# A change to a kernel

A Trainium2 kernel in raw Bass. Each change is traced through the code before it is run; then its result is given, and at the end why.

## The inputs

From the reference program:

~~~python
D_MODEL = 1024
BATCH = 1
SEQ = 256
DEPTH = 4
N_MIXERS = 3
N_A = (DEPTH + 2) // 3
N_B = (DEPTH + 1) // 3
N_C = DEPTH // 3
EPS = 1e-6
GM_CHUNK = 128
GM_GROUPS = 8
GM_INNER = 2 * D_MODEL
GM_GROUP_DIM = GM_INNER // GM_GROUPS
MLA_HEADS = 8
MLA_Q_RANK = D_MODEL // 4
MLA_KV_RANK = D_MODEL // 8
MLA_NOPE = 128
MLA_ROPE = 64
MLA_V = 128
ROPE_THETA = 10000.0
ATTN_BLOCK = 128
HG_HEADS = 8
HG_DK = 128
HG_DV = D_MODEL // HG_HEADS
HG_CHUNK = 64
FF_DIM = 2816
CONV_W = 3
DEPTH_2 = 2
D_MIX = D_MODEL
GROUP_DIM = 64
W_A = D_MIX // 4
W_SSD = D_MIX // 2
W_CONF = D_MIX - W_A - W_SSD
A_CONV = 3
SSD_HEAD_DIM = 64
SSD_HEADS = W_SSD // SSD_HEAD_DIM
SSD_GROUPS = 2
SSD_STATE = 128
SSD_CONV = 4
SSD_CHUNK = 128
SSD_XBC = W_SSD + 2 * SSD_GROUPS * SSD_STATE
CONF_KERNEL = 31
IN_COLS = 3 * W_A + W_SSD + SSD_XBC + SSD_HEADS + 2 * W_CONF
D_FF = ((8 * D_MODEL // 3 + 127) // 128) * 128
N_EXPERTS = 8
TOP_K = 2
D_FF_EXPERT = 7 * D_MODEL // 2
MOE_BLOCK = 128
EPS_2 = 1e-5
def setup_inputs(seed=0):
    out = dict(first_inputs(seed))
    for name, value in second_inputs(seed + 1).items():
        if name != "x":
            out[name + "_2"] = value
    return out
def setup_inputs(seed=0):
    import zlib
    import numpy as np
    out = dict(_drawn_inputs(seed))
    spreads = {}
    factors = {'conf_ln_g_2': 3.507,
     'conf_ln_b_2': 4.223,
     'norm_final_2': 8.125,
     'mla_q_norm_g': 3.006,
     'ssd_norm_w_2': 3.172,
     'norm_ffn_2': 2.934}
    for name, (base, spread) in spreads.items():
        noise = np.random.default_rng([zlib.crc32(name.encode()), seed]).standard_normal(out[name].shape)
        drawn = base * np.exp(spread * noise) if base else spread * noise
        out[name] = __import__('jax').numpy.asarray(drawn.astype(out[name].dtype))
    for name, factor in factors.items():
        out[name] = (out[name] * factor).astype(out[name].dtype)
    return out
~~~

## The kernel

This version passes the check below. Parts that the changes do not touch are left out, as marked.

~~~python
from contextlib import ExitStack
import concourse.bass as bass
from concourse import mybir
import numpy as np
F32 = mybir.dt.float32
I32 = mybir.dt.int32
ALU = mybir.AluOpType
ACT = mybir.ActivationFunctionType
AX_X = mybir.AxisListType.X
P = 128
TOK = 256
D = 1024
KD = D // P
DEPTH, DEPTH_2 = 4, 2
EPS, EPS_2 = 1e-6, 1e-5
FF = 2816
KF = FF // P
# ... lines 18 to 54 left out
LEVELS = [128, 64, 32, 16, 8, 4, 2, 1]
# ... lines 56 to 58 left out
ADA_TILES = 6 * D // P
ADA_FIRST = 16
ADA_RING = 4
ADA_DEEP = 8
ADA_MIXER = ADA_TILES // 2
FIRST_PARTS = [(0, 2), (2, 4), (4, 6), (6, 7), (7, 8)]
SLABS = {
    "gm_in": (2 * GM_INNER // 256, 16), "gm_out": (8, 16),
    "mla_a": (2, 16), "mla_qb": (2, 12), "mla_kvb": (1, 16), "mla_o": (4, 16),
    "hg_in": (16, 16), "hg_o": (4, 16), "ff_up": (KF, 16), "ff_down": (9, 16), "ff_last": (4, KF // 2),
    "hy_in": (11, 16), "hy_out": (4, 16), "sw_up": (KF, 16), "sw_down": (9, 16), "sw_last": (4, KF // 2),
# ... lines 70 to 84 left out
class ExpertCounts:
    def __init__(self):
# ... lines 87 to 89 left out
        for step in [None] + list(expert_order()) + ["end"]:
            if step not in (None, "end"):
# ... lines 92 to 94 left out
                if c != "down":
                    self.made[step], self.parts[step] = made, parts
                    self.bank_made[step] = [bank.get(u, 0) for u in range(units_of(r))]
# ... lines 98 to 101 left out
            jobs = {None: [("gather", 0)], "end": [("scatter", LAST_BATCH)]}.get(step) or SIDE.get(step, [])
            for kind, which in jobs:
                banks = {"gather": [6, 7][:(units_of(which) + 1) // 2], "flip": [6], "scatter": [7, 6, 7, 6]}[kind]
                for part, b in enumerate(banks):
                    self.number[kind, which, part] = n
                    self.needs[kind, which, part] = held.get(b, 0)
# ... lines 108 to 110 left out
def program_order(stages):
    out = []
    for kind, i in stages:
# ... lines 114 to 119 left out
        elif kind == "ffn":
            out += [("ff_up", i), ("ff_down", i), ("ff_last", i)]
        elif kind == "hybrid":
            out += [("hy_in", i), ("hy_out", i)]
        elif kind == "swiglu":
            out += [("sw_up", 0), ("sw_down", 0), ("sw_last", 0)]
# ... lines 126 to 128 left out
STAGES = [("ada", 0), ("gmlp", 0), ("ffn", 0), ("mla", 1), ("ffn", 1), ("hgrn", 2), ("ffn", 2),
          ("gmlp", 3), ("ffn", 3), ("final_1", 0),
          ("hybrid", 0), ("swiglu", 0), ("hybrid", 1), ("moe", 1), ("final_2", 0)]
def column_layout():
    at, n = {}, 0
    for name, cols in [
        ("ada_b", DEPTH * 48), ("mix_g", DEPTH * KD), ("ffn_g", DEPTH * KD),
        ("gm_ln_g", 2 * KG), ("gm_ln_b", 2 * KG), ("q_norm", 2), ("kv_norm", 1), ("hg_lb", DEPTH * KD),
        ("hg_norm", 1), ("ff_conv", DEPTH * KF * 8), ("final_g", KD), ("norm_mix_2", 2 * KD),
# ... lines 138 to 141 left out
    ]:
        at[name] = n
        n += cols
    return at, n
COL, NCOL = column_layout()
CONST = {"ident": 0, "ones": P, "mean": 3 * P, "tri": 4 * P, "mask": 5 * P, "neg": 13 * P, "sel": 14 * P,
         "iota": 22 * P, "prior": 23 * P, "expert": 23 * P + 8, "base": 23 * P + 16,
         "nth": 23 * P + 16 + len(MORE), "fold": 23 * P + 16 + 2 * len(MORE),
         "first": 24 * P + 16 + 2 * len(MORE)}
NCONST = 24 * P + 16 + 2 * len(MORE) + EXPERTS
CONST_FIRST = 5 * P
# ... lines 153 to 161 stand in the diff
FOLD_DOWN = [(6, 7), (4, 5), (0, 1)]
GM_PAIRS = [(4, 5), (6, 7), (0, 1)]
GM_PARTS = [(0, 4), (4, 8)]
GM_SEVENS = range(3, GM_GROUPS + 1)
UP_TILES = [m for m in range(1, KF - 1) if m % 5 in (1, 2, 4)]
DOWN_TILES = {2: 2, 4: 2, 5: 2, 7: 2, 8: 4}
PAIR = KD // 2 * P
def runs(numbers):
# ... lines 170 to 184 stand in the diff
        if m in UP_SEVENS["ff_up", layer]:
            order.append(m)
        if m and m - 1 not in UP_SEVENS["ff_up", layer]:
            order.append(m - 1)
    return {m: n + 1 for n, m in enumerate(order)}
def gm_banks(j, m):
    return up_banks(m) if j and m <= GM_GROUPS else ((m - 1) % 4, None) if j else (m % 4, None)
class Count:
    def __init__(self, sem):
        self.sem = sem
# ... lines 195 to 201 left out
    def wait(self, eng, n=1):
        self.seen[eng] = self.seen.get(eng, 0) + n
        eng.wait_ge(self.sem, self.seen[eng])
    def now(self, eng):
        return self.seen.get(eng, 0)
    def skip(self, eng, n):
        self.seen[eng] = self.seen.get(eng, 0) + n
def build(nc, ins, out, stages=STAGES):
    order = program_order(stages)
    first_slab, n = {}, 0
    for sec in order:
        first_slab[sec] = n
        n += SLABS[sec[0]][0]
    with ExitStack() as ctx:
# ... lines 216 to 221 left out
        HT = sb("HT", [P, 2 * KD, TOK])
# ... lines 223 to 227 left out
        S = sb("S", [P, 2, TOK])
# ... lines 229 to 238 left out
        mod = sb("mod", [P, DEPTH * 48])
# ... lines 240 to 271 left out
        ada_ready = [sem(f"ada_ready{n}") for n in range(ADA_DEEP)]
# ... lines 273 to 276 left out
        slab_done = sem("slab_done")
        pe_done = Count(sem("pe_done"))
        free_act = sem("free_act")
        free_dve = sem("free_dve")
# ... lines 281 to 284 left out
        dve_act = Count(sem("dve_act"))
        dve_pe = Count(sem("dve_pe"))
        h_ready = Count(sem("h_ready"))
# ... lines 288 to 356 left out
        def norm_of(kind, i):
# ... lines 358 to 360 left out
            if kind in ("hybrid", "swiglu", "moe"):
                return fresh, None, COL["norm_mix_2" if kind == "hybrid" else "norm_ffn_2"] + i * KD, None, None
            m = i * 48 + (24 if kind == "ffn" else 0)
            return fresh, m, COL["ffn_g" if kind == "ffn" else "mix_g"] + i * KD, m + KD, m + 2 * KD
        def early(kind, i):
            return kind in ("gmlp", "ffn", "mla", "hgrn", "hybrid", "swiglu") and (kind, i) != ("gmlp", 0)
        def run(do):
            for kind, i in stages:
                if kind == "final_1":
                    do["two_norms"]()
                elif kind != "ada" and (kind, i) != ("hybrid", 0):
# ... lines 372 to 375 left out
        ada_late = [B[:, 4 * n:4 * n + 4, :].rearrange("p a t -> p (a t)") for n in range(ADA_DEEP)]
        ada_mixer = [first_slot[:, D * n:D * (n + 1)] for n in range(ADA_RING)]
        ada_places, ada_loads, ada_users = {}, {}, {}
        for tile in range(ADA_FIRST, DEPTH * ADA_TILES):
            layer, t = divmod(tile, ADA_TILES)
            if layer == 0:
                b, buf, ready = ("early", tile % ADA_RING), ada_early[tile % ADA_RING], ada_ready[tile % ADA_RING]
            elif t < ADA_MIXER:
                b, buf, ready = ("late", t % ADA_DEEP), ada_late[t % ADA_DEEP], ada_ready[t % ADA_DEEP]
            elif layer == 1 and t % ADA_DEEP >= ADA_RING:
# ... lines 386 to 388 left out
            ada_loads[ready] = ada_loads.get(ready, 0) + 1
            ada_places[tile] = buf, ready, 16 * ada_loads[ready], ada_users.get(b)
# ... lines 391 to 442 left out
        A4 = A[:, 0:KF, :].rearrange("p (k j) (t c) -> p k j t c", j=2, t=2)
        conv = vec[:, COL["ff_conv"]:COL["ff_conv"] + DEPTH * KF * 8]
        conv = conv.rearrange("p (l m h c) -> p l m h c", l=DEPTH, m=KF, h=2, c=4)
# ... lines 446 to 460 left out
        def batch_at(r):
            return sum(RANK_UNITS[q] for q in BATCHES[batch_of[r]] if q < r)
# ... lines 463 to 470 left out
        def slots_before(r, c):
            if isinstance(r, int):
                return counts.slot[r, c]
            return r * SLOTS + (UP_SLOTS if c == "down" else sum(n for n, _ in UP_CHUNKS[:c]))
# ... lines 475 to 483 left out
        early_loads = len(early_guest) + sum(len(parts) for parts in early_parts.values())
        def turn_of(n):
            return n - sum(n > q for q in GUESTS)
# ... lines 487 to 489 left out
        def guest(n, lo, hi):
            parts = guest_parts[n] + (early_guest if n == GUESTS[1] else [])
            at, _, part = next(p for p in parts if p[0] <= lo and hi <= p[1])
            return part[:, lo - at:hi - at]
# ... lines 494 to 505 left out
        h_total = KD * sum(kind not in ("ada", "final_1", "moe") for kind, _ in stages)
        block = ctx.enter_context(nc.Block())
        def bank_uses(name):
            n = SLABS[name][0]
            who = {"gm_in": "act", "mla_a": "act", "mla_qb": "act", "mla_kvb": "act", "hg_in": "act"}.get(name, "dve")
            banks = {"gm_out": 4, "ff_down": 3, "ff_last": 1, "sw_down": 3, "sw_last": 1, "mla_qb": 6}.get(name, n)
            return banks, who
        before, total = {}, dict(freed)
        for sec in order:
            before[sec] = dict(total)
# ... lines 516 to 525 left out
        before["moe"] = total
        slabs_before_moe = n
        @block.sync
        def _(sp):
# ... lines 530 to 548 left out
            for name, use in order:
# ... lines 550 to 553 left out
                if (name, use) == ("hy_in", 1):
                    sp.wait_ge(ada_used, DEPTH * ADA_TILES)
# ... lines 556 to 596 left out
            def slots(r, c, e):
                at = slots_before(r, c)
                first, count = (UP_SLOTS, DOWN_SLOTS) if c == "down" else (sum(n for n, _ in UP_CHUNKS[:c]), UP_CHUNKS[c][0])
                for j in range(count):
                    n = first + j
                    b = turn_of(at + j) % BUFFERS if isinstance(r, int) else loop_buffer(n)
                    if not isinstance(r, int):
                        sp.wait_ge(moe_used, at + (j - LOOP_BUFFERS + 1))
                    elif at + j in GUESTS:
                        continue
                    elif at + j > GUESTS[-1]:
                        sp.wait_ge(moe_used, held_before(at + j) + 1)
                    elif at + j == 0:
                        continue
                    elif at + j == 4:
# ... lines 612 to 614 left out
                    elif at + j == 5:
                        sp.wait_ge(slab_done, last_out + pair_free[ring_order[0]])
                    elif at + j == 6:
                        sp.wait_ge(slab_done, slabs_before_moe)
                    elif at + j == 7:
# ... lines 620 to 627 left out
                    elif isinstance(r, int) and at + j in late_parts:
                        lo, hi = late_parts[at + j]
# ... lines 630 to 646 left out
            h_ready.wait(sp, h_total - KD)
            for m in range(4):
                h_ready.wait(sp, 2)
# ... lines 650 to 652 left out
        def _(pool):
            def add_pair(layer, m):
                g = first_slab["ff_up", layer] + m
                pool.wait_ge(w_ready[g % RING], 16 * (g // RING))
                pool.dma_start(ring[:, g % RING, 2 * PAIR:3 * PAIR], ins["w_ff_up"][layer * KF + m, :, 0:PAIR],
                               accum_op=ALU.add).then_inc(pair_added[g % RING], 16)
            pool.wait_ge(slab_done, RING)
            for n in range(ADA_FIRST, DEPTH * ADA_TILES):
                buf, ready, _, user = ada_places[n]
# ... lines 662 to 668 stand in the diff
                if layer and t in (0, ADA_MIXER):
                    pool.wait_ge(ada_used, n)
                elif user is not None:
                    pool.wait_ge(ada_used, user + 1)
# ... lines 673 to 679 stand in the diff
            mm = nc.tensor.matmul
            def slab_wait(g, r=0):
                pe.wait_ge(w_ready[g % RING], r * 16 + 16 * (g // RING))
            def banks_back(sec):
                pe.wait_ge(free_act, before[sec]["act"])
                pe.wait_ge(free_dve, before[sec]["dve"])
            def bank_wait(sec, m, r=0):
                _, who = bank_uses(sec[0])
                pe.wait_ge({"act": free_act, "dve": free_dve}[who], r + (before[sec][who] + m - 3))
# ... lines 689 to 694 left out
            def pair_as_made(bank, slot):
                for j in range(2):
                    for k in range(KD):
                        if j == 0:
                            h_ready.wait(pe)
# ... lines 700 to 744 left out
            def gemm_deep(sec, src, kt, per_tile, tile_wait):
# ... lines 746 to 748 left out
                for m in range(4):
                    if m >= 2:
                        pe.wait_ge(free_dve, before[sec]["dve"] + m - 1)
# ... lines 752 to 764 left out
            def sevens(g, banks, sums, values, summed, lo, hi, count, wait_values, by_token=False):
# ... lines 766 to 771 left out
                for n, (bank, at, stationary, kind, moving) in enumerate(jobs):
# ... lines 773 to 776 left out
                    for k in range(lo, hi):
                        a, b = stationary[:, kind, k - lo, :], moving(k)
                        last = mm(bank[:, at * P:(at + 1) * P], b if by_token else a, a if by_token else b,
                                  start=(n in (0, 2) and k == 0), stop=(n in (6, 5) and k == count - 1))
                last.then_inc(slab_done, 1)
            def sevens_folded(g, banks, sums, values, summed, wait_values):
                (x, y), z, w = [ps[b] for b in banks], ps[FOLD_THIRD], seven_w(g)
                def product(bank, at, stationary, kind, moving, start=False):
                    for k in range(KD // 2):
                        last = mm(bank[:, at * P:(at + 1) * P], stationary[:, kind, k, :], moving(k),
# ... lines 787 to 797 left out
                product(y, 1, w, 3, lambda k: summed(3, k))
                product(y, 0, w, 1, lambda k: values[:, k, 1, 0, :])
                part_copied.wait(pe)
                product(x, 0, sums, 0, lambda k: summed(0, k)).then_inc(slab_done, 1)
            def gemm_up_folded(i):
                sec = ("ff_up", i)
                g0, frees = first_slab[sec], fold_frees(i)
# ... lines 805 to 812 stand in the diff
                        pair_as_made(bank, g % RING).then_inc(slab_done, 1)
                    else:
                        pair(bank, g % RING, H).then_inc(slab_done, 1)
            def gemm_seven(sec, part_wait):
                g0 = first_slab[sec]
                pairs = FOLD_DOWN if sec[0] == "ff_down" else UP_PAIRS
                for m in range(3):
                    pe.wait_ge(free_dve, before[sec]["dve"] + (0 if m and sec[0] == "ff_down" else m - 3))
# ... lines 821 to 826 left out
            def gemm_up(sec):
                g0 = first_slab[sec]
                for t in range(1, KF):
# ... lines 830 to 832 left out
                    if t in UP_SEVENS[sec]:
                        sevens(g, up_banks(t), up_s[t % 2], H4, lambda n, k: up_t[:, n, k, :], 0, KD // 2, KD // 2, t == UP_SEVENS[sec][0])
# ... lines 835 to 838 left out
            def gemm_last(sec, src, before_banks):
                g0 = first_slab[sec]
                pe.wait_ge(free_dve, before_banks)
                for j in range(2):
                    for part in range(2):
                        g = g0 + 2 * j + part
                        slab_wait(g)
                        for k in range(PAIRS):
                            kk = part * PAIRS + k
                            last = mm(ps[2 + j][:, 0:TOK], ring[:, g % RING, k * P:(k + 1) * P], src[:, kk, :],
                                      start=(kk == 0), stop=(kk == KF - 1))
                        last.then_inc(slab_done, 1)
            def gemm_out(sec, src, tile_wait=None):
                g0 = first_slab[sec]
                for m in range(4):
# ... lines 854 to 856 left out
                    elif tile_wait is not None:
                        pe.wait_ge(free_act, before[sec]["act"] - 3 + m)
# ... lines 859 to 868 left out
            def keep_busy(bank, n):
                for _ in range(n):
# ... lines 871 to 895 left out
            def norm(kind, i):
                _, shift, _, _, _ = norm_of(kind, i)
                if kind == "moe":
# ... lines 899 to 919 left out
            def gmlp(i):
                j = i // 3
                sec, g0 = ("gm_in", j), first_slab[("gm_in", j)]
                if i == 0:
                    banks_back(sec)
                    for k in range(KD):
                        for n, (lo, _) in enumerate(FIRST_PARTS):
                            if k == lo:
                                pe.wait_ge(w_first[n], 16)
                        h_ready.wait(pe)
# ... lines 930 to 937 left out
                for m in range(1 if i else RING, GM_GROUPS + 1):
# ... lines 939 to 945 left out
                    for t in range(2):
                        for k in range(KD):
                            if i and m == 1 and t == 0:
                                h_ready.wait(pe)
# ... lines 950 to 960 left out
                for m in range(GM_GROUPS + 1, 2 * GM_GROUPS):
# ... lines 962 to 964 left out
                    if i and m == GM_GROUPS + 2:
                        pe.wait_ge(free_act, before[sec]["act"] + GM_GROUPS + 1)
# ... lines 967 to 1002 left out
            def ffn(i):
                gemm_up_folded(i)
                gemm_seven(("ff_down", i), lambda lo, hi: g_ready.wait(pe, 2 * (hi - lo)))
                gemm_last(("ff_last", i), A, before[("ff_down", i)]["dve"] + 1)
            def swiglu(_):
                gemm_up(("sw_up", 0))
                plain = UP_SEVENS["sw_up", 0][0]
                def part_wait(lo, hi):
                    if lo == 0:
                        pe.wait_ge(free_dve, before[("sw_up", 0)]["dve"] + plain)
                    g_ready.wait(pe, 2 * (hi - lo) - (0 if lo else plain))
                gemm_seven(("sw_down", 0), part_wait)
                gemm_last(("sw_last", 0), A, before[("sw_down", 0)]["dve"] + 1)
            def mla(i):
# ... lines 1017 to 1021 left out
                pe.wait_ge(free_act, before[("mla_a", 0)]["act"] + 1)
# ... lines 1023 to 1045 left out
                for b in range(4):
                    pe.wait_ge(free_act, before[("mla_qb", 0)]["act"] + 3 + b)
# ... lines 1048 to 1052 left out
                for b in range(4):
                    if b == 3:
                        pe.wait_ge(free_dve, before[sec]["dve"] + 1)
# ... lines 1056 to 1082 left out
                pe.wait_ge(free_act, before[("mla_o", 0)]["act"] - 4)
                pe.wait_ge(free_dve, before[("mla_kvb", 0)]["dve"] + 4)
                for h in range(3):
                    scores(h)
                pe.wait_ge(free_act, before[("mla_o", 0)]["act"])
# ... lines 1088 to 1095 left out
            def hgrn(i):
# ... lines 1097 to 1116 left out
                def products(n):
                    if n < 0:
                        pe.wait_ge(free_act, before[sec]["act"] + 8)
# ... lines 1120 to 1166 left out
            def hybrid(i):
                sec, g0 = ("hy_in", i), first_slab[("hy_in", i)]
                a0, d0 = before[sec]["act"], before[sec]["dve"]
                def half(t, j):
                    if j == 0:
                        slab_wait(g0 + t)
                        if 4 <= t < 10:
                            pe.wait_ge(free_dve, d0 + max(t - 4, 1))
                        elif t == 10:
                            pe.wait_ge(free_act, a0 + 1)
                    for k in range(KD):
                        if t == 1 and j == 0:
                            h_ready.wait(pe)
# ... lines 1180 to 1253 left out
                for n in range(2, 22):
                    half(n // 2, n % 2)
                    for part in behind.get(n, []):
                        part()
                sec, g0 = ("hy_out", i), first_slab[("hy_out", i)]
                pe.wait_ge(free_act, before[sec]["act"])
                for m in range(4):
                    slab_wait(g0 + m)
                    if m == 1:
                        pe.wait_ge(free_dve, before[sec]["dve"])
# ... lines 1264 to 1276 left out
            def moe(_):
# ... lines 1278 to 1285 left out
                banks_back("moe")
# ... lines 1287 to 1303 left out
                def slot_ready(r, n):
                    if isinstance(r, int):
                        turn = turn_of(n)
                        if n == GUESTS[0]:
                            pe.wait_ge(guest_ready, 16 * sum(len(parts) for parts in guest_parts.values()))
# ... lines 1309 to 1367 left out
                def side(step):
                    for kind, which in SIDE.get(step, []):
                        {"gather": gather, "flip": flip, "scatter": scatter}[kind](which)
                def up(r, c):
# ... lines 1372 to 1375 left out
                    n = sum(k for k, _ in UP_CHUNKS[:c]) if loop else counts.slot[r, c]
# ... lines 1377 to 1458 left out
            run({"norm": norm, "two_norms": two_norms, "ada": lambda _: None, "gmlp": gmlp, "ffn": ffn, "mla": mla, "hgrn": hgrn,
                 "hybrid": hybrid, "swiglu": swiglu, "moe": moe})
        @block.scalar
        def _(act):
# ... lines 1463 to 1493 left out
            def norm(kind, i):
                _, shift, _, _, _ = norm_of(kind, i)
# ... lines 1496 to 1499 left out
                af(small[:, 24:26], ps[{"moe": 5, "final_2": 3}.get(kind, 6)][:, 0:2], ACT.Sqrt, bias=eps[:, 0:1] if shift is not None else eps[:, 1:2])\
                    .then_inc(root_done.tick(), 1)
                if (kind, i) == ("gmlp", 0):
                    dve_act.wait(act)
                    for k in range(KD):
# ... lines 1505 to 1509 left out
                        af(H[:, k, :], T[:, k, :], ACT.Identity, bias=mod[:, k:k + 1], scale=acol[:, k:k + 1])\
                            .then_inc(h_ready.sem, 1)
                elif shift is not None:
                    for k in range(KD):
                        dve_act.wait(act)
                        af(H[:, k, :], T[:, k, :], ACT.Identity, bias=mod[:, shift + k:shift + k + 1])\
                            .then_inc(h_ready.sem, 1)
# ... lines 1517 to 1521 left out
            def ada(_):
# ... lines 1523 to 1563 left out
            def ffn(i):
                sec = ("ff_up", i)
                g0 = first_slab[sec]
                f0 = before[sec]["dve"]
                frees = fold_frees(i)
# ... lines 1569 to 1578 left out
                def centre(m):
                    if m in UP_SEVENS[sec]:
                        act.wait_ge(free_dve, f0 + frees[m])
# ... lines 1582 to 1588 left out
                    if m >= 4:
                        act.wait_ge(g_ready.sem, i * KF + (m - 3))
                    else:
                        act.wait_ge(free_dve, f0)
                    for half in range(2):
                        c = COL["ff_conv"] + i * KF * 8 + m * 8 + half * 4
# ... lines 1595 to 1597 left out
                def silu(m):
                    if m in UP_SEVENS[sec]:
                        taps_made.wait(act)
                    else:
                        act.wait_ge(free_dve, f0 + frees[m])
                    af(C[:, m % 4, 0, :], C[:, m % 4, 0, :], ACT.Silu).then_inc(silu_done.sem, 1)
                for m in range(KF + 2):
                    if m in UP_SEVENS[sec]:
                        copies(m)
                    if 1 <= m <= KF:
# ... lines 1608 to 1614 left out
            def swiglu(_):
                g0 = first_slab[("sw_up", 0)]
                y0_made.wait(act)
                af(C[:, 0, 0, :], S[:, 0, :], ACT.Silu).then_inc(silu_done.sem, 1)
                for m in range(1, KF):
                    if m in UP_SEVENS["sw_up", 0]:
# ... lines 1621 to 1626 left out
            def mla(_):
# ... lines 1628 to 1687 left out
            def hgrn(_):
# ... lines 1689 to 1756 left out
                act.wait_ge(free_act, before[("hg_in", 0)]["act"] + 14)
# ... lines 1758 to 1768 left out
            def hybrid(i):
                sec, g0 = ("hy_in", i), first_slab[("hy_in", i)]
                d0 = before[sec]["dve"]
# ... lines 1772 to 1803 left out
                act.wait_ge(free_dve, d0 + 3)
# ... lines 1805 to 1814 left out
                act.wait_ge(free_dve, d0 + 5)
# ... lines 1816 to 1833 left out
            def moe(_):
# ... lines 1835 to 1851 left out
                def rows(r):
                    nu, loop = units_of(r), not isinstance(r, int)
                    bank0, at = (4, 0) if loop else (y_bank[r], batch_at(r))
# ... lines 1855 to 1858 left out
                    for g in range(4):
                        for u in range(1 if loop else nu):
                            ins = af(dst[(at + u) * UNIT:(at + u + 1) * UNIT, g * TOK:(g + 1) * TOK],
# ... lines 1862 to 1881 left out
            run({"norm": norm, "two_norms": two_norms, "ada": ada, "gmlp": gmlp, "ffn": ffn, "mla": mla, "hgrn": hgrn,
                 "hybrid": hybrid, "swiglu": swiglu, "moe": moe})
        @block.vector
        def _(dve):
            tt, ts, stt = nc.vector.tensor_tensor, nc.vector.tensor_scalar, nc.vector.scalar_tensor_tensor
            mixer_tiles = [0] * DEPTH
# ... lines 1888 to 1911 left out
            def u_tiles(nxt, k, n):
                for t in range(k, k + n):
                    if nxt[0] == "final_1":
                        col = V("norm_mix_2", t)
                    else:
                        _, shift, gain, _, _ = norm_of(*nxt)
# ... lines 1918 to 1920 left out
            def next_columns(nxt):
                _, shift, gain, scale, _ = norm_of(*nxt)
# ... lines 1923 to 1941 left out
            def sums_of_weights(g, sums, n):
                dve.wait_ge(w_ready[g % RING], 16 * (g // RING))
                w, sums = seven_w(g)[:, :, 0:n, :], sums[:, :, 0:n, :]
                tt(sums[:, 2], w[:, 0], w[:, 2], ALU.subtract)
                step(tt(sums[:, 0], w[:, 2], w[:, 3], ALU.add))
                step(tt(sums[:, 1], sums[:, 0], w[:, 0], ALU.subtract))
                tt(sums[:, 3], w[:, 1], sums[:, 1], ALU.subtract).then_inc(weights_summed.tick(), 1)
# ... lines 1949 to 1955 stand in the diff
                    dve.wait_ge(pair_added[g % RING], 16 * additions(first_slab, layer, m))
                step(tt(sums[:, 1], w[:, 2], w[:, 3], ALU.add))
                tt(sums[:, 0], sums[:, 1], w[:, 0], ALU.subtract)
                tt(sums[:, 3], w[:, 1], sums[:, 1], ALU.add).then_inc(weights_summed.tick(), 1)
            def gm_weight_sums(j, n):
                g = first_slab["gm_out", j] + n
                if n > 1:
# ... lines 1963 to 1969 left out
                sums_of_weights(g, seven_s[n % 2], hi - lo)
            def up_weight_sums(sec, m):
                if m in UP_SEVENS[sec]:
                    g = first_slab[sec] + m
                    dve.wait_ge(slab_done, g - 1)
                    if sec[0] == "ff_up":
                        sums_on_pair(sec[1], m, up_s[m % 2])
# ... lines 1977 to 1984 stand in the diff
            def together(banks, first, second, scratch):
                x, y = ps[banks[0]], ps[banks[1]]
                one, u, uu = scratch[:, 0:P], scratch[:, P:TOK], scratch[:, TOK:2 * TOK]
                def two(ap):
                    return ap.rearrange("p (o t) -> p o t", o=1).to_broadcast([P, 2, P])
                step(nc.vector.tensor_copy(one, x[:, 0:P]))
                tt(first[:, 0, :], one, x[:, P:2 * P], ALU.add)
# ... lines 1992 to 1999 left out
            def up_together(sec, m, first, second):
# ... lines 2001 to 2003 left out
                nc.vector.memset(small[:, 44:45], 0.0).then_inc(free_dve, 1)
            def up_folded(i, m, out):
                (x, y), add = [ps[b] for b in fold_banks(m)], folded[m % 2]
                dve.wait_ge(slab_done, first_slab["ff_up", i] + m + 1)
                tt(halves(out)[:, :, 0:P], halves(add[:, 0:TOK]), halves(y[:, 0:TOK]), ALU.add)
                tt(halves(out)[:, :, P:TOK], halves(add[:, TOK:2 * TOK]),
                   x[:, 0:P].rearrange("p (o t) -> p o t", o=1).to_broadcast([P, 2, P]), ALU.add).then_inc(free_dve, 1)
            def residual(sec, per_bank, gated, nxt, between=lambda m: None, gain=None, seven=None, pairs=UP_PAIRS):
# ... lines 2012 to 2028 left out
                to = squares_c if nxt[0] == "moe" else T
                ahead = nxt[0] in ("final_1", "moe") or early(*nxt)
                for m in range(3):
# ... lines 2032 to 2034 left out
                    add(m, 2 * m, 2, seven_out(m, pairs) if seven else bank).then_inc(free_dve, 1)
                    dve.wait_ge(free_dve, before[sec]["dve"] + m + 1)
# ... lines 2037 to 2042 left out
                if ahead:
                    if nxt[0] != "final_1":
# ... lines 2045 to 2061 left out
                add(3, 7, 1, ps[3] if seven else ps[7]).then_inc(free_dve, 1)
                dve.wait_ge(free_dve, before[sec]["dve"] + 4)
                if nxt[0] == "moe":
# ... lines 2065 to 2071 left out
                if ahead and nxt[0] != "moe":
# ... lines 2073 to 2086 left out
            def norm(kind, i):
                fresh, shift, gain, scale, gate = norm_of(kind, i)
                if kind == "moe" or (kind, i) == ("gmlp", 0):
# ... lines 2090 to 2101 left out
                if kind == "final_2":
                    row = ps[6][:, TOK:512].rearrange("p (o t) -> p o t", o=1).to_broadcast([P, 2, TOK])
                    for m in range(4):
                        tt(H[:, 2 * m:2 * m + 2, :], squares_c[:, 2 * m:2 * m + 2, :], row, ALU.mult).then_inc(h_ready.sem, 2)
                    return
                for k in range(KD):
# ... lines 2108 to 2116 left out
                    else:
                        ins.then_inc(h_ready.sem, 1)
                if early(kind, i):
                    first_values(first_section(kind, i), shift is not None)
            def two_norms():
# ... lines 2122 to 2132 left out
                for k in range(KD):
                    tt(H[:, k, :], U[:, k, 0:TOK], ps[6][:, TOK:512], ALU.mult).then_inc(h_ready.sem, 1)
# ... lines 2135 to 2138 left out
            def ada_next(n):
                buf, ready, count, _ = ada_places[n]
                dve.wait_ge(ready, count)
                ada_tile(buf, n).then_inc(ada_used, 1)
            def ada_mixer_tiles(layer, n):
                for _ in range(n):
                    ada_next(layer * ADA_TILES + ADA_MIXER + mixer_tiles[layer])
                    mixer_tiles[layer] += 1
            def ada_mixer_bias(layer):
                assert mixer_tiles[layer] == ADA_TILES - ADA_MIXER
                ada_bias(layer * ADA_TILES + ADA_MIXER, (layer + 1) * ADA_TILES)
# ... lines 2150 to 2152 left out
            def ada(_):
# ... lines 2154 to 2175 left out
            def value_slabs(j):
                g0, f0, first = first_slab["gm_in", j], before["gm_in", j]["act"], GM_SEVENS[0]
# ... lines 2178 to 2191 left out
            def gmlp(i):
                j = i // 3
                f0 = before[("gm_in", j)]["act"]
# ... lines 2195 to 2201 left out
                if i == 0:
# ... lines 2203 to 2205 left out
                    for layer in range(DEPTH):
                        for lo, hi in runs(UP_SEVENS["ff_up", layer]):
                            taps = conv[:, layer, lo:hi, 1, 0:3]
# ... lines 2209 to 2285 left out
                residual(("gm_out", j), 2, True, ("ffn", i), between, seven=("gm_out", j) if i else None)
# ... lines 2287 to 2300 left out
            def ffn(i):
                sec = ("ff_up", i)
                frees = fold_frees(i)
                def taps(m):
                    seven = m in UP_SEVENS[sec]
# ... lines 2306 to 2309 left out
                    dve.wait_ge(act_conv, i * KF + m + 1)
                    for d in (1, 2):
                        for half in range(2):
                            c = COL["ff_conv"] + i * KF * 8 + m * 8 + half * 4
# ... lines 2314 to 2316 left out
                        if d == 1:
                            ins.then_inc(conv_step, 1)
                            dve.wait_ge(conv_step, i * KF + m + 1)
# ... lines 2320 to 2322 left out
                    else:
                        ins.then_inc(free_dve, 1)
                        dve.wait_ge(free_dve, before[sec]["dve"] + frees[m])
# ... lines 2326 to 2329 left out
                def made(count):
                    dve.wait_ge(g_ready.sem, i * KF + count)
                for m in range(KF + 2):
                    if m in UP_SEVENS[sec]:
                        up_folded(i, m, up_out[m % 2])
                    up_value_sums(sec, m)
                    if 1 <= m <= KF:
# ... lines 2337 to 2340 left out
                    if m == KF - 2:
                        weight_sums(("ff_down", i), 0)
                    if i + 1 < DEPTH and m in UP_TILES:
                        ada_next(n + UP_TILES.index(m))
                    if m in (9, 17):
                        value_sums(m // 8 - 1, made)
                silu_done.skip(dve, KF)
                value_sums(2, made)
                def down_tiles(k):
                    at = n + len(UP_TILES) + sum(count for other, count in DOWN_TILES.items() if other < k)
                    for t in range(at, at + DOWN_TILES[k]):
                        ada_next(t)
                def between(m):
                    for k in ((1, 2, 3, 4), (5, 6, 7), (8,), ())[m]:
                        if i + 1 < DEPTH and k in DOWN_TILES and k in (4, 7):
                            down_tiles(k)
                        weight_sums(("ff_down", i), k)
                        if i + 1 < DEPTH and k in DOWN_TILES and k not in (4, 7):
                            down_tiles(k)
                    if i + 1 < DEPTH and m == 2:
# ... lines 2361 to 2363 left out
                    if i + 1 < DEPTH and m == 3:
                        ada_mixer_tiles(i + 1, (1, 4, 4)[i])
                last = i == DEPTH - 1
                nxt = ("final_1", 0) if last else (["gmlp", "mla", "hgrn"][(i + 1) % 3], i + 1)
                residual(("ff_down", i), 4, True, nxt, between, COL["final_g"] if last else None, ("ff_last", i), FOLD_DOWN)
            def swiglu(_):
                s0 = silu_done.now(dve)
                plain = UP_SEVENS["sw_up", 0][0]
                def product(m):
                    dve.wait_ge(silu_done.sem, s0 + m + 1)
                    if m < plain:
                        value = ps[up_banks(m)[0]][:, TOK:512] if m else S[:, 1, :]
                        tt(A[:, m, :], C[:, m, 0, :], value, ALU.mult).then_inc(free_dve, 1)
                    else:
                        tt(A[:, m, :], C[:, m % 4, 0, :], C[:, m % 4, 1, :], ALU.mult).then_inc(g_ready.sem, 1)
                def made(n):
                    dve.wait_ge(free_dve, before[("sw_up", 0)]["dve"] + plain)
                    dve.wait_ge(g_ready.sem, DEPTH * KF + n - plain)
                for m in range(KF):
                    if m >= plain:
                        up_together(("sw_up", 0), m, C[:, m % 4, 0, :], C[:, m % 4, 1, :])
                    up_value_sums(("sw_up", 0), m)
                    up_weight_sums(("sw_up", 0), m + 2)
                    if m in (10, 18):
                        value_sums(m // 8 - 1, made)
                    elif m == KF - 2:
                        weight_sums(("sw_down", 0), 0)
                    product(m)
                silu_done.skip(dve, KF)
# ... lines 2393 to 2397 left out
            def mla(_):
# ... lines 2399 to 2402 left out
                a0 = before[("mla_a", 0)]["act"]
# ... lines 2404 to 2415 left out
                q0 = before[("mla_qb", 0)]["act"]
# ... lines 2417 to 2423 left out
                for b in range(4):
                    keys_made.wait(dve)
                    tt(A[:, 8 + 2 * b:10 + 2 * b, :], ps[b][:, :].rearrange("p (a t) -> p a t", a=2),
                       wide(R[:, :], 2), ALU.mult).then_inc(free_dve, 1)
# ... lines 2428 to 2455 left out
                residual(("mla_o", 0), 1, True, ("ffn", 1), between)
            def hgrn(_):
                lb = lbs[:, 0:4, :]
                src = vec[:, COL["hg_lb"]:COL["hg_lb"] + DEPTH * KD].rearrange("p (d k) -> p d k", d=DEPTH)
# ... lines 2460 to 2469 left out
                f0, g0 = before[("hg_in", 0)]["act"], first_slab[("hg_in", 0)]
# ... lines 2471 to 2500 left out
                def differences(n):
                    left, right, mid = level_halves(bc, LEVELS[n])
                    to_left, to_right, _ = level_halves(hg_e[n % 3].rearrange("p a c -> p (a c)"), LEVELS[n])
# ... lines 2504 to 2507 left out
                def decayed(n):
                    left, right, _ = level_halves(hg_e[n % 3].rearrange("p a c -> p (a c)"), LEVELS[n])
# ... lines 2510 to 2584 left out
                residual(("hg_o", 0), 1, True, ("ffn", 2), between)
            def hybrid(i):
                sec, g0 = ("hy_in", i), first_slab[("hy_in", i)]
                a0, d0 = before[sec]["act"], before[sec]["dve"]
# ... lines 2589 to 2604 left out
                def ssd_taps(t, k0, nth):
# ... lines 2606 to 2614 left out
                    ins.then_inc(free_dve, 1)
                act_done.wait(dve)
                dve.wait_ge(slab_done, g0 + 2)
                tt(A[:, 8:10, :].rearrange("p a t -> p (a t)"), A[:, 0:2, :].rearrange("p a t -> p (a t)"), ps[1][:, :],
                   ALU.mult).then_inc(free_dve, 1)
                dve.wait_ge(free_dve, d0 + 1)
# ... lines 2621 to 2698 left out
                tt(A[:, 12:14, :].rearrange("p a t -> p (a t)"), A[:, 10:12, :].rearrange("p a t -> p (a t)"), ps[1][:, :],
                   ALU.mult).then_inc(free_dve, 1)
                dve.wait_ge(free_dve, d0 + 6)
# ... lines 2702 to 2713 left out
                for k in range(2):
                    ins = tt(B[:, 24 + k, :], A[:, 6 + k, :], ps[2][:, k * TOK:(k + 1) * TOK], ALU.mult)
                    if k == 0:
                        ins.then_inc(free_dve, 1)
                ins.then_inc(y_made.tick(), 1)
                residual(("hy_out", i), 1, False, ("moe", 1) if i else ("swiglu", 0))
            def moe(_):
# ... lines 2721 to 2783 left out
                def put(dst, what, nu, at, off=0):
                    for t in range(2):
                        ins = ts(dst[:, t, off * UNIT:(off + nu) * UNIT], iota[:, 0:nu * UNIT], passes[:, 2 + t, at],
                                 passes[:, what + t, at], ALU.is_equal, ALU.mult)
# ... lines 2788 to 2812 left out
                for c, (r, _) in enumerate(MORE):
# ... lines 2814 to 2835 left out
                def put_gates(b):
                    dst, at = gplace[flip_of[b]], 0
                    for r in BATCHES[b]:
                        ins = put(dst, 4, units_of(r), slice(TURN[r], TURN[r] + 1), at)
                        at += units_of(r)
                    if at < 4:
                        ins = nc.vector.memset(dst[:, :, at * UNIT:P], 0.0)
# ... lines 2843 to 2859 left out
                def take_gates(b, at):
                    dve.wait_ge(side_done, at + 1)
# ... lines 2862 to 2867 left out
                def add(at):
                    dve.wait_ge(side_taken, at)
                    for m in range(4):
                        dve.wait_ge(side_done, at + (m + 1))
# ... lines 2872 to 2874 left out
                def side(step):
                    for kind, which in SIDE.get(step, []):
# ... lines 2877 to 2917 left out
            for b in range(CREDIT):
                nc.vector.memset(small[:, 48 + b:49 + b], 0.0).then_inc(free_act, 1)
                nc.vector.memset(small[:, 56 + b:57 + b], 0.0).then_inc(free_dve, 1)
            run({"norm": norm, "two_norms": two_norms, "ada": ada, "gmlp": gmlp, "ffn": ffn, "mla": mla, "hgrn": hgrn,
                 "hybrid": hybrid, "swiglu": swiglu, "moe": moe})
# ... lines 2923 to 3070 left out
~~~

## The check

Each version is built for the chip and then run in the instruction-level simulator with its race detector on. The run must end, and the outputs must be finite and agree with the reference within bounds. A version can fail by a data race, a semaphore race, a deadlock, NaN or inf, wrong values, a read of memory that it has not written, or a refusal by the build. The simulator fills memory that was never written with NaN and refuses most reads of bytes that still belong to an earlier tile. The race detector takes semaphore waits and drains, with what follows from them, as order. Queue order serves between TensorE's matmuls and transposes, except in the row-tile case below; on another engine it does not order a compute instruction's write after an earlier compute instruction's read, whatever the distance. It also counts as data races, when nothing orders them, two engines on one PSUM bank and 32-partition quadrant, reads included; two matmuls from different row tiles of one tiling mode into one bank and quadrant; and two Pool instructions in which different Q7 cores both read or both write the same 16 partitions, the cores being counted from each operand's start partition. A wait on an engine's compute instruction covers its earlier compute instructions. Most reads of SBUF or PSUM bytes last written under another tensor's name are refused, padding included.

## Change 1, to the kernel above

~~~diff
--- before.py
+++ after.py
@@ -153,9 +153,9 @@
 VEC_FIRST = DEPTH * 48 + DEPTH * KD
 PAIRS = KF // 2
 PAIR_PARTS = [(0, 4), (4, 8), (8, PAIRS)]
-UP_SEVENS = {("sw_up", 0): range(3, KF)}
+UP_SEVENS = {("sw_up", 0): range(2, KF)}
 for layer in range(DEPTH):
-    UP_SEVENS["ff_up", layer] = range(3, KF - 1)
+    UP_SEVENS["ff_up", layer] = range(2, KF)
 UP_PAIRS = [(2, 3), (4, 7), (5, 6), (0, 1)]
 FOLD_PAIRS = [(3, 4), (5, 0), (1, 2)]
 FOLD_THIRD = 7
@@ -170,15 +170,15 @@
     edges = [m for m in numbers if m - 1 not in numbers]
     return [(lo, next(m for m in range(lo, KF + 1) if m not in numbers)) for lo in edges]
 STEP_OF = {t: (UP_TILES[t - ADA_DEEP] if t - ADA_DEEP < len(UP_TILES) else KF) for t in range(ADA_DEEP, ADA_MIXER)}
-PAIRS_BEFORE = {t: range(3 if t == ADA_DEEP else min(STEP_OF[t - 1] + 5, KF), min(STEP_OF[t] + 5, KF)) for t in STEP_OF}
+PAIRS_BEFORE = {t: range(4 if t == ADA_DEEP else min(STEP_OF[t - 1] + 5, KF), min(STEP_OF[t] + 5, KF)) for t in STEP_OF}
 def up_banks(m):
     return UP_PAIRS[(m - 2) % 4] if m > 1 else (m, None)
 def fold_banks(m):
-    return FOLD_PAIRS[m % 3] if m > 2 else (m, None)
+    return FOLD_PAIRS[(m + 1) % 3] if m > 1 else (m, None)
 def additions(first_slab, layer, m):
     g = first_slab["ff_up", layer] + m
     return sum((first_slab["ff_up", i] + k) % RING == g % RING and (i, k) <= (layer, m)
-               for i in range(DEPTH) for k in UP_SEVENS["ff_up", i][1:])
+               for i in range(DEPTH) for k in UP_SEVENS["ff_up", i][2:])
 def fold_frees(layer):
     order = []
     for m in range(KF + 1):
@@ -662,7 +662,7 @@
                 layer, t = divmod(n, ADA_TILES)
                 if layer and ADA_DEEP <= t < ADA_MIXER:
                     for m in PAIRS_BEFORE[t]:
-                        if m in UP_SEVENS["ff_up", layer - 1][1:]:
+                        if m in UP_SEVENS["ff_up", layer - 1][2:]:
                             add_pair(layer - 1, m)
                 if layer and t == 0:
                     pool.wait_ge(slab_done, first_slab[("ff_up", layer - 1)])
@@ -673,7 +673,7 @@
                 elif layer == 1 and t >= ADA_MIXER:
                     pool.wait_ge(slab_done, first_slab["mla_a", 0])
                 pool.dma_start(buf, ins["w_ada"][n]).then_inc(ready, 16)
-            for m in UP_SEVENS["ff_up", DEPTH - 1][1:]:
+            for m in UP_SEVENS["ff_up", DEPTH - 1][2:]:
                 add_pair(DEPTH - 1, m)
         @block.tensor
         def _(pe):
@@ -805,8 +805,8 @@
                 for t in range(1, KF):
                     g, bank = g0 + t, ps[fold_banks(t)[0]]
                     slab_wait(g)
-                    if t > 3:
-                        pe.wait_ge(free_dve, before[sec]["dve"] + max(frees[m] for m in {4: (0,), 5: (1, 2)}.get(t, (t - 3,))))
+                    if t > 2:
+                        pe.wait_ge(free_dve, before[sec]["dve"] + max(frees[m] for m in {3: (0,), 4: (1,)}.get(t, (t - 3,))))
                     if t in UP_SEVENS[sec]:
                         sevens_folded(g, fold_banks(t), up_s[t % 2], H4, lambda n, k: up_t[:, n, k, :], t == UP_SEVENS[sec][0])
                     elif t == 1:
@@ -1949,7 +1949,7 @@
             def sums_on_pair(layer, m, sums):
                 g = first_slab["ff_up", layer] + m
                 w = seven_w(g)
-                if m == UP_SEVENS["ff_up", layer][0]:
+                if m in UP_SEVENS["ff_up", layer][0:2]:
                     dve.wait_ge(w_ready[g % RING], 16 * (g // RING))
                     step(tt(w[:, 2], w[:, 2], w[:, 0], ALU.add))
                 else:
@@ -1977,8 +1977,8 @@
                     else:
                         sums_of_weights(g, up_s[m % 2], KD // 2)
             def up_value_sums(sec, m):
-                if m == 1 and UP_SEVENS[sec]:
-                    dve.wait_ge(slab_done, first_slab[sec] + 2)
+                if m == 0:
+                    dve.wait_ge(slab_done, first_slab[sec] + 1)
                     (sums_of_values_negated if sec[0] == "ff_up" else sums_of_values)(H4, up_t)
             def halves(ap):
                 return ap.rearrange("p (o t) -> p o t", o=2)
~~~

### Trace

1. The hunks, in order.
- `UP_SEVENS`: sw_up goes from 3..21 to 2..21 (KF = 22); ff_up goes from 3..20 to 2..21. Tile 2 and, for ff, tile 21 become "seven" tiles.
- `PAIRS_BEFORE`: the first range starts at 4 instead of 3.
- `fold_banks`: `FOLD_PAIRS[(m + 1) % 3]` for m > 1. PSUM banks 0 to 5 change owners.
- `additions`, the Pool loop and the last Pool loop: `[1:]` becomes `[2:]`, so added pairs start at m = 4. Semaphores `pair_added`, `w_ready`.
- `gemm_up_folded`: the bank wait on `free_dve` starts at t = 3 with a new map.
- `sums_on_pair`: the first two sevens (m = 2, 3) do the addition on Vector.
- `up_value_sums`: runs at m == 0 after slab_done of first + 1, instead of at m == 1 after first + 2.

2. Ring additions. The old list `[1:]` of 3..20 is 4..20; the new `[2:]` of 2..21 is 4..21. Pool therefore adds pairs 4..21, and m = 2, 3 are done by Vector. `sums_on_pair` waits on `pair_added` for m not in `UP_SEVENS[...][0:2]` = {2, 3}. The sets match. `additions` counts `(i, k) <= (layer, m)` over the same `[2:]`, so 16 per addition agrees with Pool's increments.

3. PAIRS_BEFORE coverage. `UP_TILES` takes m in 1..20 with m % 5 in (1, 2, 4): 1, 2, 4, 6, 7, 9, 11, 12, 14, 16, 17, 19, which is 12 tiles. ADA_MIXER = 24, so t runs 8..23. STEP_OF is 1, 2, 4, 6, 7, 9, ..., 19 for t = 8..19, then 22 for t = 20..23. The range for t = 8 is range(4, 6) = 4, 5; t = 9 gives 6; t = 10 gives 7, 8; t = 19 (step 19) ends at min(24, 22) = 22. All of 4..21 is covered once. The old start 3 was already filtered by `[1:]`, so starting at 4 loses nothing.

4. Could Pool's new pair 21 deadlock with ada loads? `add_pair(layer, 21)` comes before the ada load whose step + 5 first exceeds 21: step 16 gives range up to 21, step 17 gives 21. So pair 21 is queued at t = 18 (STEP_OF[18] = 17), before that load. It waits for `w_ready` of slab 21 of ff_up. RING's value is left out; slab 21 loads once slab 21 - RING is released by slab_done. Its ada tile is consumed at Vector step 17. The old pair 20 was queued at step 16 (range(min(14+5), 21) = 19, 20), the same distance of four tiles ahead. Slab 21 with step 17 is again four ahead, so the distance follows the existing pattern.

5. fold_frees by hand. `order` appends m if a seven, then m - 1 if m - 1 is not a seven, for m in 0..KF (22). New: m = 0 none; m = 1 appends 0; m = 2 appends 2, then 1; m = 3 appends 3; and on to 21; m = 22: 22 is not in the range, and m - 1 = 21 is a seven, so nothing. Order 0, 2, 1, 3, 4, ..., 21; frees[0] = 1, frees[2] = 2, frees[1] = 3, frees[m] = m + 1 for m ≥ 3. Total 22, as before.

6. Does the Vector loop free in that order? At trip m: `up_folded` for a seven increments `free_dve`, then `up_value_sums`, then in `1 <= m <= KF` the taps of m - 1 (the left-out lines). Taps for a non-seven increment `free_dve`. Trip 1 frees 0; trip 2 frees 2 then 1; trip 3 frees 3. It agrees. Scalar waits `f0 + frees[m]` in `centre` and in `silu` use the same table. Trip m = 22 runs up_folded only if 22 is a seven; it is not.

7. Bank map. New: m = 2 → FOLD_PAIRS[0] = (3, 4); m = 3 → (5, 0); m = 4 → (1, 2); m = 5 → (3, 4). Tile 0 uses banks 0 and 5, tile 1 bank 1. FOLD_THIRD is 7. Old: m = 3 → (3, 4), 4 → (5, 0), 5 → (1, 2), tile 2 in bank 2. The rotation is shifted by one tile.

8. PE waits. t = 2 writes banks 3, 4 with no per-tile wait now. Old: t = 3 first wrote 3, 4 with no wait either (`t > 3`), so the claim on 3 and 4 rested on the section's entry. That entry lies in left-out lines; it is not altered by the diff. Banks 3, 4 at t = 2 come one tile earlier, but the entry wait precedes tile 1's issue, so if it covers bank 3 and 4 for t = 3 by count, it covers it for t = 2. t = 3 writes (5, 0): needs tile 0 freed, map {3: (0,)} gives frees[0] = 1. The old t = 4 had the same with `(0,)`. t = 4 writes (1, 2): needs tile 1, frees[1] = 3. Bank 2 is unused now by tile 2. t = 5: (3, 4) waits frees[2] = 2, already implied by t = 4's wait of 3. t = 6: (5, 0) frees[3] = 4. t = 7: frees[4] = 5. Right banks each time.

9. Is tile 0's bank really free at frees[0]? For later tiles Scalar also reads banks in the copies and centre parts. In taps, a non-seven's Vector step waits for `act_conv` at `i * KF + m + 1` before its increment, so Scalar's centre read of that tile precedes. Bank 7, the third bank, is reused each tile; `part_copied.wait(pe)` guards inside `sevens_folded`, whose count per seven comes from Scalar's `copies(m)`, called for every m in UP_SEVENS. Both loops use the same set, so counts match.

10. Deadlock test around t = 4: it waits for the free of tile 1, made in trip 2 by Vector after `up_folded(2)`, which needs slab_done of tile 2. `sevens_folded(2)` needs `up_s[0]` from `up_weight_sums(sec, 2)` and `up_t` from `up_value_sums`. In the swiglu loop the call is `up_weight_sums(sec, m + 2)` after `up_value_sums(m)`; so at m = 0 it makes tile 2. In ffn the matching lines are left out. With that form, trip 0 makes the value sums then tile 2's weight sums. Tile 2's sums wait `slab_done >= g - 1` = first + 1, that is tile 0 done; tile 0 needs no Vector work of the loop. No cycle. Tile 3's sums at trip 1 wait first + 2, tile 1 done; t = 1 is plain. Scalar's act_conv for tile 0 needs no Vector work of the loop. It closes.

11. `up_value_sums` at m = 0 waits slab_done first + 1: tile 0 done. H must be complete. `pair_as_made` waits `h_ready` for every k when j == 0, and the `elif t == 1` is followed by `pair_as_made(bank, ...).then_inc(slab_done, 1)` in `gemm_up_folded`. The loop begins at t = 1, and tile 0 is made elsewhere, in left-out lines. Could tile 0 complete before H is complete? Under `early`, for ("gmlp", 0) excepted, `first_values(first_section(kind, i), ...)` in Vector's `norm` prepares something for the first tile.

12. Correcting the scope of that question: who writes H? In ffn the norm is shifted, so Scalar writes `H[:, k, :]` with `ACT.Identity` and increments `h_ready`. The first tile (t = 0) for early kinds is made ahead of H from U, its values entering through `first_values` once the root is known, which is why `loop t == 1` alone takes `h_ready.wait(pe)`. hybrid likewise waits `h_ready` at `t == 1 and j == 0`, and gmlp at `m == 1 and t == 0`. So tile 1 is the first consumer of H on PE, and tile 0's product does not depend on H.

13. Order therefore: `slab_done >= first + 1` proves tile 0's matmuls finished, which were issued before any `h_ready.wait`. It does not prove Scalar's eight H writes have completed. The old wait, first + 2, came after tile 1, whose matmuls had waited for all eight `h_ready` increments; that carried Scalar's writes to Vector. The new wait drops this edge.

14. Does another wait of Vector cover H? The `slab_done` waits of `sums_on_pair` come later and for tile 2 only give first + 1. Vector's own part of norm writes T and ticks toward `dve_act`, running ahead of Scalar; no `h_ready` wait on Vector is printed. `act_conv` for tile 0 comes at trip 1 in taps, after the read. In `first_values`, left out, a wait on Scalar for tile 0's values might exist, but its bytes are S and the like; the printed Scalar order shows `root_done`, then H tiles, then later `ffn`.

15. Would that hidden line close it? In swiglu the norm is unshifted: Vector itself writes H and increments `h_ready.sem`, so there H is Vector's own, though the Trainium skill says a same-engine read after a write needs a semaphore; the read of H after Vector's own writes is not proved by slab_done first + 1 either. In ffn the unlike engine is Scalar, and the eight Identity activations may still be running while Vector forms `up_t` from H4. Bytes: `H[:, k, :]`, k = 0..7, all halves read by the sums.

16. Remaining places. `up_s[m % 2]`: tile 2 uses up_s[0], tile 3 up_s[1], tile 4 rewrites up_s[0] at trip 2 after a wait of slab_done g - 1 = first + 3, tile 2 done; sound. sw `up_banks(2)` = (2, 3) as before; its `plain` becomes 2, and `free_dve` then gives 2 products plus 20 `up_together`, 22 in total. `made` and `part_wait` use `plain`. The taps for tile 21 are folded by `runs(UP_SEVENS[...])`, range (2, 22): `next(... m in range(lo, KF + 1) if m not in numbers)` gives 22; legal.

17. Weighing. Bank rotation, frees, additions and ada queueing all agree. The fault that stands is the moved value sums: their wait now ends at tile 0, which by the printed `h_ready` waits comes before H is read, so Vector reads H unordered against its writer. The detector should flag this at the first ffn. What could overturn the forecast is a left-out wait in `first_values` or in `up_value_sums`'s callers.

Verdict before the run: it fails with a data race (chance of passing: 24 in 100).

### Result

The version failed with a data race.

~~~text
RaceCondition: Single-core race (core 0)
READ(HT) without proper synchronization with prior op WRITE(HT) which is Activation instruction #57, but this READ is only synchronized with Activation instructions through #56.
Prior Instruction I-16485 : ACT Activation wait:S[dve_act]>=12 out=[dt.float32@HT_set:[[4096, 128], [1, 256]]] in=[dt.float32@HT_set+2048:[[4096, 128], [1, 256]], dt.float32@mod_set+24:[[192, 128], [1, 1]], 1, 0] func=ActivationFunctionType.Identity  update:S[h_ready]++1
Current Instruction I-18808 : DVE TensorTensor wait:S[slab_done]>=25 out=[dt.float32@A_set+5632:[[8192, 128], [1, 512]]] in=[dt.float32@HT_set:[[4096, 128], [512, 4], [1, 128]], dt.float32@HT_set+128:[[4096, 128], [512, 4], [1, 128]]] op=AluOpType.subtract 
~~~

## Trying a fix

Step 13 found it. `slab_done>=25` is first slab 24 plus 1, tile 0 of the first ffn. Activation #57 is `H[:, 0, :]`; Vector's cover ends at #56. Restoring `+ 2` waits for tile 1, whose matmuls take all eight `h_ready` counts, and keeps the sums in trip 0.

~~~diff
--- before.py
+++ after.py
@@ -1979,5 +1979,5 @@
             def up_value_sums(sec, m):
                 if m == 0:
-                    dve.wait_ge(slab_done, first_slab[sec] + 1)
+                    dve.wait_ge(slab_done, first_slab[sec] + 2)
                     (sums_of_values_negated if sec[0] == "ff_up" else sums_of_values)(H4, up_t)
             def halves(ap):
~~~

Tile 1 is plain and `gemm_up_folded` puts no `free_dve` wait on it, so Vector can wait for it in trip 0 without a cycle; tile 2, which needs the sums, comes later on PE. In sw_up a left-out wait of tile 1 on `product(0)` would deadlock, but bank 1 makes that unlikely. The larger risk is a second fault in left-out lines: first use of `up_s[0]`, Scalar's copies of tile 2, or the new seven tile 21. Chance of passing: 73 in 100.

The patched version passed the check.

The run confirms that ordering the sums after tile 1 in trip 0 closes the race without a deadlock; the patched version was not run on a chip. The patch cures the fault but adds more order than needed: the sums need H, not tile 1's finished matmuls. The threshold is again the one of the kernel before the change, while the sums stay in trip 0. The forecast on sw_up's bank waits guessed at left-out lines. No run tested the bank rotation or tile 21 alone.

## Why change 1 failed

The deciding rule is the check's: between two engines, only semaphore waits and drains, with what follows from them, give order. The kernel before the change was protected by the wait for tile 1. The Trainium skill's architecture overview calls unsynchronised access by two engines to the same memory a real hazard, so a chip could sum old H values; not run.

The trace in hindsight. The forecast was right. Step 13 decided it: "The new wait drops this edge". Steps 11 to 13 reach the reported pair.

Step 14 is false where it speaks of "The `slab_done` waits of `sums_on_pair`": that function waits on `w_ready` or `pair_added`, and the wait `slab_done, g - 1` stands in `up_weight_sums`. Its value for tile 2, first + 1, is right.

Step 4 errs in "Its ada tile is consumed at Vector step 17". Step 17 has index 10 in `UP_TILES`, so `ada_next(n + UP_TILES.index(m))` takes tile 10 there, if `n`, whose line is left out, is the layer's first tile, as the 12 tiles of `UP_TILES` and 12 of `DOWN_TILES` against `ADA_MIXER` = 24 imply. The load of t = 18 reuses that tile's slot (`t % ADA_DEEP`), and tile 18 itself is taken in `down_tiles`. The order of pair 21 is not affected.

Step 12's account that tile 0 is "made ahead of H from U" rests on left-out lines, as do the entry wait in step 8 and the place of tile 0 in step 11. The result settles the doubt for ffn in steps 14, 15 and 17: no hidden wait in `first_values` orders H for Vector. The swiglu doubt in step 15 was not reached by the failing run. The patched version passed there too, with the wait for tile 1; the `h_ready` wait of that tile in `gemm_up` likely stands in left-out lines.

To carry over. When an instruction is moved earlier and its semaphore threshold lowered, list every conflicting access that the old threshold covered, directly or through another engine's waits, and check that the new threshold or another wait still covers each one.
